# A change to a kernel

A Trainium2 kernel in raw Bass. Each change is traced through the code before it is run; then its result is given, and at the end why.

## The inputs

From the reference program:

~~~python
D_MODEL = 1024
BATCH = 1
SEQ = 256
DEPTH = 2
CHUNK = 64
D_CONV = D_MODEL // 4
CONV_WIDTH = 31
SB_HEAD_DIM = 64
D_SB = D_MODEL // 2
N_SB_HEADS = D_SB // SB_HEAD_DIM
RET_HEAD_DIM = 64
D_RET = D_MODEL // 4
N_RET_HEADS = D_RET // RET_HEAD_DIM
D_MIX = D_CONV + D_SB + D_RET
D_IN_PROJ = 2 * D_CONV + 3 * D_SB + 4 * D_RET
D_FF = ((8 * D_MODEL // 3 + 127) // 128) * 128
Q_BLOCK = 128
ROPE_BASE = 10000.0
EPS = 1e-6
GRID_W = 64
CTX_LEN = 256
N_HEADS = 8
Q_LORA = 384
KV_LORA = 256
QK_NOPE = 64
QK_ROPE = 32
V_HEAD = 64
ATTN_SCALE = (QK_NOPE + QK_ROPE) ** -0.5
HY_WIDTH = 512
HY_EMB = 17
HY_FILTER_HIDDEN = 64
HY_DECAY_MIN = -math.log(1e-2) / 1.5
HY_DECAY_MAX = -math.log(1e-2) / 0.3
D_FF_2 = 2816
N_EXPERTS = 8
TOP_K = 2
N_DENSE = (DEPTH + 1) // 2
N_MOE = DEPTH // 2
KV_START = Q_LORA
HY_START = KV_START + KV_LORA + QK_ROPE
GATE_START = HY_START + 3 * HY_WIDTH
IN_COLS = GATE_START + 2 * D_MODEL
_drawn_inputs = setup_inputs
def setup_inputs(seed=0):
    out = dict(first_inputs(seed))
    for name, value in second_inputs(seed + 1).items():
        if name != "x":
            out[name + "_2"] = value
    return out
def setup_inputs(seed=0):
    import zlib
    import numpy as np
    out = dict(_drawn_inputs(seed))
    spreads = {}
    factors = {'ffn1_norm': 2.791,
     'conv_ln_g': 4.416,
     'conv_ln_b': 5.982,
     'ret_norm_g': 5.092,
     'ffn2_norm': 4.08,
     'ctx_2': 3.856,
     'norm1_g_2': 3.638,
     'norm2_g_2': 4.852,
     'q_norm_g_2': 8.0,
     'kv_norm_g_2': 8.0,
     'w_uk_2': 2.801,
     'hy_short_b_2': 4.221,
     'hy_b1_2': 8.0,
     'hy_b2_2': 5.566,
     'hy_freq_2': 8.0,
     'hy_decay_2': 4.145,
     'final_g_2': 2.843}
    for name, (base, spread) in spreads.items():
        noise = np.random.default_rng([zlib.crc32(name.encode()), seed]).standard_normal(out[name].shape)
        drawn = base * np.exp(spread * noise) if base else spread * noise
        out[name] = __import__('jax').numpy.asarray(drawn.astype(out[name].dtype))
    for name, factor in factors.items():
        out[name] = (out[name] * factor).astype(out[name].dtype)
    return out
~~~

## The kernel

This version passes the check below. Parts that the changes do not touch are left out, as marked.

~~~python
from contextlib import ExitStack
import math
import concourse.bass as bass
from concourse import mybir
import numpy as np
F32 = mybir.dt.float32
F32R = mybir.dt.float32r
ALU = mybir.AluOpType
ACT = mybir.ActivationFunctionType
AX = mybir.AxisListType
T = 256
D = 1024
KT = D // 128
FF = 2816
NF = FF // 128
# ... lines 16 to 23 left out
RAW = 11
SPLIT = 6
FFU = 3 * NF
# ... lines 27 to 33 left out
PER = {
    ("pe", "items"): {"act_to_pe": 3, "dve_to_pe": 16},
    ("act", "items"): {"pe_to_act": 9, "dve_to_act": 1},
    ("dve", "items"): {"pe_to_dve": 2, "act_to_dve": 13, "dve_done": 3},
}
def ffn_order():
    out = []
    for f in range(NF):
        out += [("gate", f), ("up", f)]
        if f >= 2:
            out.append(("down", f - 2))
    return out + [("down", NF - 2), ("down", NF - 1)]
FFN = ffn_order()
AT = {x: i for i, x in enumerate(FFN)}
# ... lines 48 to 50 left out
def item_order():
    order = []
    for g in range(NG):
        order += [(kind, g, j) for kind in ("gate", "up") for j in range(GROUPS[g] // 128)]
# ... lines 55 to 58 left out
class Heard:
    def __init__(self, name, sems):
        self.name = name
        self.seen = {k: 0 for k in sems}
        self.base = {k: 0 for k in sems}
    def next(self, k):
        self.seen[k] += 1
        return self.base[k] + self.seen[k]
    def enter(self, loop, reg):
        per = PER[(self.name, loop)]
        self.keep = (dict(self.seen), dict(self.base))
        for k in self.seen:
            if per.get(k, 0):
                self.base[k] = self.base[k] + self.seen[k] + reg * per[k]
                self.seen[k] = 0
        self.start = dict(self.seen)
    def leave(self, loop, trips):
        per = PER[(self.name, loop)]
        seen, base = self.keep
        got = {k: self.seen[k] - self.start[k] for k in seen if self.seen[k] != self.start[k]}
        assert got == {k: v for k, v in per.items() if v}, (self.name, loop, got)
        for k in seen:
            self.seen[k] = seen[k] + trips * per.get(k, 0)
            self.base[k] = base[k]
def program(nc, A, out):
    with ExitStack() as ctx:
        def sb(name, shape, dt=F32):
            return ctx.enter_context(nc.sbuf_tensor(name, shape, dt))
        def sem(name):
            return ctx.enter_context(nc.semaphore(name))
        raw_at = (nc.sbuf_base + 31) // 32 * 32
        raw = sb("raw", [128, RAW, 1024])
        wlo = nc.alloc_sbuf_tensor_at("wlo", [128, RAW, 1024], F32R, offset=raw_at)
        whi = sb("whi", [128, SPLIT, 1024], F32R)
# ... lines 93 to 100 stand in the diff
        Glo = sb("Glo", [128, KT, T], F32R)
        G = nc.alloc_sbuf_tensor_at("gscratch", [128, 2 * KT * T], F32, offset=g_at)
# ... lines 103 to 108 stand in the diff
        MR = nc.alloc_sbuf_tensor_at("MR", [128, 512], F32, offset=m_at + 20480)
        sgt = nc.alloc_sbuf_tensor_at("sgt", [128, 2, GROUP], F32, offset=m_at)
        hdt = nc.alloc_sbuf_tensor_at("hdt", [128, 2, GROUP], F32, offset=m_at + 4096)
        hgi = nc.alloc_sbuf_tensor_at("hgi", [128, 2, GROUP], F32R, offset=m_at + 28672)
        hgo = nc.alloc_sbuf_tensor_at("hgo", [128, 2, GROUP], F32R, offset=m_at + 32768)
        Yhi = nc.alloc_sbuf_tensor_at("Yhi", [128, D], F32R, offset=m_at + 8192)
        Ylo = nc.alloc_sbuf_tensor_at("Ylo", [128, D], F32R, offset=m_at + 12288)
        route = nc.alloc_sbuf_tensor_at("route", [128, 6, 256], F32, offset=m_at + 16384)
        sel = nc.alloc_sbuf_tensor_at("sel", [128, 2, 128], F32R, offset=m_at + 22528)
        selT = nc.alloc_sbuf_tensor_at("selT", [128, T], F32R, offset=m_at + 23552)
        slots = nc.alloc_sbuf_tensor_at("slots", [128, 2 * NE, 4], F32, offset=m_at + 24576)
        plan = nc.alloc_sbuf_tensor_at("plan", [128, 64], mybir.dt.int32, offset=m_at + 24832)
        now = nc.alloc_sbuf_tensor_at("now", [128, 8], F32, offset=m_at + 25088)
        kplan = sb("kplan", [128, 672])
        ident = sb("ident", [128, 128])
        ones = sb("ones", [128, 128])
        tri = sb("tri", [128, 128])
        blk = sb("blk", [128, 128])
        perm64 = sb("perm64", [128, 128])
        perm96 = sb("perm96", [96, 96])
        selk = sb("selk", [128, 2, 96])
        mask = sb("mask", [128, 128])
        identR = sb("identR", [128, 128], F32R)
        negR = sb("negR", [128, 128], F32R)
        mcos = sb("mcos", [96, T])
        msin = sb("msin", [96, T])
        rows = S[:, 0:640].rearrange("p (a b) -> p a b", b=128)
        PV = sb("PV", [128, 5, 128])
        PL = sb("PL", [128, 96])
        CS = sb("CS", [128, KT, 32])
        MOD = sb("MOD", [128, 2, 48, 2])
        GS = sb("GS", [128, 2, 2, 2, KT])
        R = sb("R", [128, T])
        rt = sb("rt", [128, KT, NE])
        earlier = sb("earlier", [128, NE, NE])
        small = sb("small", [128, 64])
# ... lines 145 to 163 left out
        ACC = ctx.enter_context(nc.psum_tensor("ACC", [128, KT, T], F32))
        W = ctx.enter_context(nc.psum_tensor("W", [128, 4, 512], F32))
        hs = {n: sem(n) for n in ("pe_to_act", "pe_to_dve", "act_to_pe", "act_to_dve", "dve_to_pe",
                                  "dve_to_act", "act_done", "dve_done", "dve_to_pool", "act_to_pool")}
        pe_to_act, pe_to_dve, act_to_pe, act_to_dve, dve_to_pe, dve_to_act, act_done, dve_done = (
            hs[n] for n in ("pe_to_act", "pe_to_dve", "act_to_pe", "act_to_dve", "dve_to_pe", "dve_to_act",
                            "act_done", "dve_done"))
        dve_to_pool, act_to_pool = hs["dve_to_pool"], hs["act_to_pool"]
        landed = [sem(f"landed{s}") for s in range(RAW)]
        weight_high = sem("weight_high")
        weight_split = sem("weight_split")
        weight_used = sem("weight_used")
        consts_in = sem("consts_in")
        vectors_in = sem("vectors_in")
        table_in = sem("table_in")
        stored = sem("stored")
        kept_in = sem("kept_in")
# ... lines 181 to 186 stand in the diff
        z_ready, z_taken, soft, cum_in, cum_ready, cum_taken, w_ready, y_ready, y_high, y_split = (
            sem(n) for n in ("z_ready", "z_taken", "soft", "cum_in", "cum_ready", "cum_taken", "w_ready", "y_ready",
                             "y_high", "y_split"))
        rot_ready, rot_done, ret_ready, ret_decayed, ret_out, ret_y, means, centered, squares, variances = (
            sem(n) for n in ("rot_ready", "rot_done", "ret_ready", "ret_decayed", "ret_out", "ret_y", "means",
                             "centered", "squares", "variances"))
        dev_ready, conv_scaled, ret_scaled, tail_high, tail_split = (
            sem(n) for n in ("dev_ready", "conv_scaled", "ret_scaled", "tail_high", "tail_split"))
        block = ctx.enter_context(nc.Block())
        def cols(w, n0, n, kt=KT):
            return (w[0:kt * 128, n0:n0 + n].rearrange("(k p) n -> p k n", p=128), kt, n)
        def ffn_units(wg, wu, u0, wd):
            us = []
            for kind, f in FFN:
                if kind == "down":
                    us.append((wd[f * 128:(f + 1) * 128, :].rearrange("p (k n) -> p k n", k=KT), KT, 128))
                else:
                    us.append(cols(wg if kind == "gate" else wu, (u0 if kind == "up" else 0) + f * 128, 128))
            return us
        def item_units(wg, wu, wd):
            us = []
            for kind, g, j in ITEM:
                n = GROUPS[g]
                if kind == "down":
                    row = g * GROUP + j * 128
                    us.append((wd[row:row + 128, :].rearrange("p (k n) -> p k n", k=KT), KT, 128))
                else:
                    kt = 1024 // n
                    w = (wg if kind == "gate" else wu)[j * kt * 128:(j + 1) * kt * 128, g * GROUP:g * GROUP + n]
                    us.append((w.rearrange("(k p) n -> p k n", p=128), kt, n))
            return us
# ... lines 218 to 226 left out
        def qkv_units(l, full):
            us = [cols(A["w_uq_2"][l], h * 96, 96, 3) for h in range(8)] if full else []
            us += [cols(A["w_uk_2"][l], j * 128, 128, 2) for j in range(4)]
            return us + [cols(A["w_uv_2"][l], j * 128, 128, 2) for j in range(4)]
        def merge_units(l):
            us = []
            for n in range(KT):
                us += [cols(A["w_in_2"][l], GATE0 + n * 128, 128), cols(A["w_in_2"][l], GATE0 + D + n * 128, 128),
                       cols(A["w_br_attn_2"][l], n * 128, 128, 4), cols(A["w_br_hy_2"][l], n * 128, 128, 4)]
            return us
        def in1_units(l):
# ... lines 238 to 242 left out
            us = [cols(w, a, 128) for a in at]
            us += [cols(w[512 * a:512 * a + 512], 2560, 256, 4) for a in range(2)]
            us += [cols(w, 2816 + 128 * n, 128) for n in range(2)]
            return us + [cols(w[256 * a:256 * a + 256], 1536, 512, 2) for a in range(4)]
# ... lines 247 to 254 left out
        PHASES1 = (("ffn1", FFU), ("in", IN1), ("out", KT), ("ffn2", FFU))
        MIXES = (("c0", 0, True), ("x0", 0, True), ("c1", 1, False), ("x1", 1, True))
        start, sizes = {}, {}
        at = 0
        for l in range(2):
            for name, n in PHASES1:
                start[name, l], sizes[name, l] = at, n
                at += n
        for inst, l, full in MIXES:
            phases = [("ffx", FFU), ("ffc", FFU)] if inst == "c1" else []
            phases += [(inst + "in", 18 if full else 3), (inst + "qkv", 16 if full else 8)]
            phases += [(inst + "merge", 32), (inst + "out", KT)] if full else []
            for name, n in phases:
                start[name], sizes[name] = at, n
# ... lines 269 to 274 stand in the diff
            return W[:, h, :] if h < 4 else ACC[:, 2 * (h - 4):2 * (h - 4) + 2, :].rearrange("p a t -> p (a t)")
        SZ, SE = (S[:, i * 3072:(i + 1) * 3072].rearrange("p (h n) -> p h n", h=8) for i in range(2))
        ACC4 = ACC[:, :, :].rearrange("p (b x) t -> p b (x t)", x=2)
        YT = W[:, :, :].rearrange("p b (x t) -> p (b x) t", x=2)
        RT = TT[:, :, :].rearrange("p (a j) t -> p a j t", a=2)
        DS = SE[:, 0:4, :]
        side = lambda h: slice(h % 2 * 64, h % 2 * 64 + 64)
        def mod_slot(u):
            s = u % MODS
            return S[:, s * 1024:(s + 1) * 1024] if s < 6 else M[:, 2048 + (s - 6) * 1024:2048 + (s - 5) * 1024]
# ... lines 285 to 313 left out
        for inst, l, full in MIXES:
            if inst == "c1":
                LONG += [1024] * (2 * FFU)
# ... lines 317 to 340 left out
        at = 0
# ... lines 342 to 347 left out
        at = 0
# ... lines 349 to 354 left out
        def _(sp):
            def load(g, unit, i=None):
                src, kt, nn = unit
                item = 0 if i is None else i * FFU
                if g >= RAW:
                    sp.wait_ge(weight_used, g - RAW + 1 + item)
                s = g % RAW
                sp.dma_start(raw[:, s, 0:kt * nn].rearrange("p (k n) -> p k n", k=kt), src).then_inc(landed[s], 16)
            def stream(name, units, then={}):
                assert sizes[name] == len(units), name
                for n, unit in enumerate(units):
# ... lines 366 to 419 left out
            with sp.Fori(0, n_items) as i:
                units = expert(i)
                for n in range(RAW, FFU):
                    load(MOE + n, units[n], i)
                units = expert(i + 1)
                for n in range(RAW):
                    load(MOE + FFU + n, units[n], i)
# ... lines 427 to 459 left out
        def _(pe):
            heard = Heard("pe", hs)
            mm = nc.tensor.matmul
            def f32(o, a, b, start=True, stop=True):
                return mm(o, a, b, start=start, stop=stop, skip_group_check=True)
            def mm3(o, wh, wl, xh, xl, start, stop, swap=False):
                for i, (a, b) in enumerate(((wh, xh), (wh, xl), (wl, xh))):
                    if swap:
                        a, b = b, a
                    last = mm(o, a, b, start=start and i == 0, stop=stop and i == 2, skip_group_check=True)
                return last
            def linear(p, units, x, to, token_major=(), by_tile=False, group=None):
                N = len(units)
                for n, (kt, nn) in enumerate(units):
                    if group is not None and n == 2:
                        turn_rows(group, ACC4[:, 0, :])
# ... lines 476 to 478 left out
                    wh, wl = whi[:, (p + n) % SPLIT, :], wlo[:, (p + n) % RAW, :]
                    xh, xl = x(n)
                    parts = [slice(0, T)] if n not in token_major else [slice(0, 128), slice(128, T)]
                    for ts in parts:
                        for k in range(kt):
                            if by_tile and n == 0:
                                pe.wait_ge(dve_to_pe, heard.next("dve_to_pe"))
                            w_h, w_l = wh[:, k * nn:(k + 1) * nn], wl[:, k * nn:(k + 1) * nn]
                            o = W[0:nn, n % 4, 0:T] if len(parts) == 1 else W[:, n % 4, ts]
                            last = mm3(o, w_h, w_l, xh[:, k, ts], xl[:, k, ts], k == 0, k == kt - 1, swap=len(parts) > 1)
                    last.then_inc(weight_used, 1)
                for n in range(max(N - 4, 0), N):
# ... lines 491 to 497 left out
            def modulate(group, k0, k1, o):
                for k in range(k0, k1):
                    for c in range(2):
                        u = 16 * group + 2 * k + c
                        pe.wait_ge(mod_landed[u % MODS], 16 * (u // MODS + 1))
                    for j in range(4):
                        w = mod_slot(16 * group + 2 * k + j // 2)[:, j % 2 * 512:j % 2 * 512 + 512]
                        last = f32(o[32 * j:32 * j + 32, :], CS[:, k, :], w, k == 0, k == KT - 1)
                    last.then_inc(mod_used, 2)
            def turn_rows(group, o):
                pe.wait_ge(rows_ready, group + 1)
                for n in range(4):
                    w = slice(n * 128, (n + 1) * 128)
                    last = nc.tensor.transpose(o[:, w], MR[:, w], ident[:, :])
                last.then_inc(rows_turned, 1)
            def ffn(name, group=None):
# ... lines 514 to 520 stand in the diff
                        pe.wait_ge(dve_to_pe, heard.next("dve_to_pe"))
                        for d in range(KT):
                            w = slice(d * 128, (d + 1) * 128)
                            last = mm3(ACC[:, d, :], wh[:, w], wl[:, w], hhi[:, f % 2, :], hlo[:, f % 2, :],
                                       f == 0 and d % 2 == 0, f == NF - 1)
# ... lines 526 to 537 stand in the diff
                def split(n):
                    pe.wait_ge(weight_split, p + n + 1)
                    return whi[:, (p + n) % SPLIT, :], wlo[:, (p + n) % RAW, :]
                def column(n):
                    wh, wl = split(n)
                    if n >= 4:
                        pe.wait_ge(proj_out, outs + n - 3)
                    for k in range(KT):
                        if n == 0:
                            pe.wait_ge(dve_to_pe, heard.next("dve_to_pe"))
                        w = slice(k * 128, (k + 1) * 128)
                        last = mm3(W[:, n % 4, 0:T], wh[:, w], wl[:, w], Hhi[:, k, :], Hlo[:, k, :], k == 0, k == KT - 1)
                    last.then_inc(weight_used, 1)
                def rows(n, kt, nn, k0):
                    wh, wl = split(n)
                    for a in range(2):
                        ts = slice(a * 128, a * 128 + 128)
                        for k in range(kt):
                            w = slice(k * nn, (k + 1) * nn)
                            last = mm3(W[:, a, 0:nn], wh[:, w], wl[:, w], Hhi[:, k0 + k, ts], Hlo[:, k0 + k, ts],
                                       k0 + k == 0, k0 + k == KT - 1, swap=True)
                    last.then_inc(weight_used, 1)
                def scores(i):
# ... lines 561 to 563 left out
                    for b in range(4):
                        h = 4 * i + b
                        q, k = QK1[side(h), h // 2, :], QK1[side(h), 4 + h // 2, :]
                        f32(ACC4[:, b, 0:256], k[:, 0:128], q, True, False)
                        mm(ACC4[:, b, 0:128], identR[:, :], negR[:, :], start=False, stop=True, skip_group_check=True)
                        f32(ACC4[:, b, 256:384], k[:, 128:256], q[:, 128:256], True, False)
                        last = mm(ACC4[:, b, 256:384], identR[:, :], negR[:, :], start=False, stop=True,
                                  skip_group_check=True)
                    last.then_inc(z_ready, 1)
                def sums(i):
# ... lines 574 to 577 left out
                    for b in range(4):
                        h = 4 * i + b
                        f32(ACC4[:, b, 0:256], tri[:, :], SE[:, h, 0:256], True, False)
                        f32(ACC4[:, b, 128:256], ones[:, :], SE[:, h, 256:384], False, True)
                        last = f32(ACC4[:, b, 256:384], tri[:, :], SE[:, h, 256:384])
                    last.then_inc(cum_ready, 1)
                def values(i):
                    pe.wait_ge(w_ready, 2 * l + i + 1)
                    for b in range(4):
                        h = 4 * i + b
                        v = slice(h * 64, (h + 1) * 64)
# ... lines 589 to 597 left out
                def ret_scores():
                    pe.wait_ge(cum_taken, 2 * l + 2)
                    for h in range(4):
                        q, k = QKR[side(h), h // 2, :], QKR[side(h), 2 + h // 2, :]
                        f32(ACC4[:, h, 0:256], k[:, 0:128], q)
                        last = f32(ACC4[:, h, 256:384], k[:, 128:256], q[:, 128:256])
                    last.then_inc(ret_ready, 1)
                def ret_values():
                    pe.wait_ge(ret_decayed, l + 1)
                    pe.wait_ge(proj_out, outs + 20)
                    for h in range(4):
                        v, at = slice(h * 64, (h + 1) * 64), h // 2 * T
# ... lines 610 to 617 left out
                for n in range(9):
                    if n == 2:
                        turn_rows(3 * l, ACC4[:, 0, :])
# ... lines 621 to 653 left out
                for n, k in enumerate(OUT_ORDER):
                    wh, wl = split(n)
# ... lines 656 to 663 left out
                    last.then_inc(weight_used, 1)
# ... lines 665 to 731 left out
            def mix2(inst, full):
                x = inst[0] == "x"
                norm()
                linear(start[inst + "in"], IN2(full), lambda n: (Hhi, Hlo), to_in2(full), by_tile=True,
                       group=5 if inst == "c0" else None)
# ... lines 737 to 760 left out
            def gather(tok):
                for k in range(KT):
                    for a in range(2):
                        last = mm(GP[:, k, :], tok[:, a, k * 128:(k + 1) * 128], sel[:, a, :], start=a == 0, stop=a == 1,
                                  skip_group_check=True)
                last.then_inc(pe_to_act, 1)
            def scatter(r):
                for d in range(4):
                    for y in (Yhi, Ylo):
                        at = (4 * r + d) * 128
                        last = mm(ACC[:, 4 + d, :], y[:, at:at + 128], selT[:, :], start=y is Yhi, stop=y is Ylo,
                                  skip_group_check=True)
# ... lines 773 to 779 left out
            def item(i):
                pe.wait_ge(act_to_pe, heard.next("act_to_pe"))
                for n, (kind, g, j) in enumerate(ITEM):
# ... lines 783 to 788 left out
                    pe.wait_ge(weight_split, MOE + n + 1 + i * FFU)
                    wh, wl = whi[:, (MOE + n) % SPLIT, :], wlo[:, (MOE + n) % RAW, :]
# ... lines 791 to 805 left out
                    last.then_inc(weight_used, 1)
# ... lines 807 to 865 left out
            for inst, l, full in MIXES:
                if inst == "c1":
                    for name in ("ffx", "ffc"):
                        norm(squared=name == "ffx")
                        ffn(name)
# ... lines 871 to 874 left out
            for a in range(2):
                for k in range(KT):
                    for i, h in enumerate((Hhi, Hlo)):
# ... lines 878 to 881 left out
            for i, h in enumerate((Hhi, Hlo)):
# ... lines 883 to 897 left out
            for c in range(4):
                last = mm(ACC[:, c, :], selT[:, 0:128], selT[:, :], start=c % 2 == 0, stop=True, skip_group_check=True)
# ... lines 900 to 922 left out
        def _(act):
# ... lines 924 to 932 left out
            def upto(n, end=MOE):
                while done[0] < min(n, end):
                    g = done[0]
                    act.wait_ge(landed[g % RAW], 16 * (g // RAW + 1))
                    if g >= SPLIT:
                        act.wait_ge(weight_used, g - SPLIT + 1)
                    A_(whi[:, g % SPLIT, 0:LONG[g]], raw[:, g % RAW, 0:LONG[g]], ACT.Copy).then_inc(weight_high, 1)
                    done[0] += 1
            def linear(p, units, to, evac):
                for n in range(len(units)):
                    upto(p + n + 1 + LEAD)
                    if to(n) == "act":
                        act.wait_ge(weight_used, p + n + 1)
                        evac(n, W[:, n % 4, :]).then_inc(act_to_pe, 1)
            def norm(src, kt=KT, shift=None, dst=None, at=0, after="one", ahead=None, o=W[:, 0, 0:T]):
                if after == "one":
                    act.wait_ge(dve_to_act, heard.next("dve_to_act"))
                for k in range(kt if after != "squared" else 0):
                    if after == "tiles":
                        act.wait_ge(dve_to_act, heard.next("dve_to_act"))
                    A_(TT[:, k, :], src[:, k, :], ACT.Square).then_inc(act_to_pe, 1)
                if ahead is not None:
                    upto(ahead)
                act.wait_ge(pe_to_act, heard.next("pe_to_act"))
                A_(R[:, :], o, ACT.Sqrt, bias=epsc, scale=1.0 / (kt * 128)).then_inc(act_to_dve, 1)
                if dst is not None:
                    for k in range(kt):
                        act.wait_ge(dve_to_act, heard.next("dve_to_act"))
                        A_(dst[:, at + k, :], TT[:, k, :], ACT.Identity,
                           bias=zeroc if shift is None else shift(k)).then_inc(act_to_dve, 1)
            def rows_out(group, o):
                act.wait_ge(mod_used, 16 * group + 16)
                A_(MR[:, :], o, ACT.Copy).then_inc(rows_ready, 1)
            def ffn(p):
                N, at = FFU, AT
                def high(f):
                    act.wait_ge(dve_to_act, heard.next("dve_to_act"))
                    if f >= 2:
                        act.wait_ge(weight_used, p + at[("down", f - 2)] + 1)
                    A_(hhi[:, f % 2, 0:T], hd[:, f % 3, 0:T], ACT.Copy).then_inc(act_to_dve, 1)
# ... lines 973 to 980 stand in the diff
                    upto(p + n + SPLIT + 1)
                high(NF - 1)
                upto(p + N + AHEAD - 1)
            def mix1(l):
                p = start["in", l]
                def evac(n):
                    b = W[:, n % 4, 0:T]
                    if n < 2:
                        return A_(CA[:, n, :], b, ACT.Copy)
# ... lines 990 to 995 left out
                    return A_(GR[:, n - 18, :], b, ACT.Silu)
                def take(i):
                    four = slice(4 * i, 4 * i + 4)
                    act.wait_ge(z_ready, 2 * l + i + 1)
                    A_(SZ[:, four, :], ACC4[:, :, 0:384], ACT.Copy, scale=0.125)
                    A_(SE[:, four, :], ACC4[:, :, 0:384], ACT.Abs, scale=0.125).then_inc(z_taken, 1)
                    act.wait_ge(z_taken, 2 * l + i + 1)
                    link(A_(SE[:, four, :], SE[:, four, :], ACT.Exp, scale=-1.0))
                def soften(i):
                    four = slice(4 * i, 4 * i + 4)
                    A_(SE[:, four, :], SE[:, four, :], ACT.Ln, bias=onec).then_inc(soft, 1)
                def weigh(i):
                    four = slice(4 * i, 4 * i + 4)
                    act.wait_ge(cum_taken, 2 * l + i + 1)
                    A_(SZ[:, four, :], SZ[:, four, :], ACT.Exp).then_inc(w_ready, 1)
                for n in range(IN1):
# ... lines 1012 to 1019 left out
                    if n not in (16, 20, 21, 22):
                        act.wait_ge(weight_used, p + n + 1)
# ... lines 1022 to 1040 left out
                for i in range(2):
                    last = A_(TT[:, i, :], CY[:, i, :], ACT.Silu, bias=PL[:, 28 + i:29 + i])
# ... lines 1043 to 1047 left out
            def out_and_square(p, res):
                def evac(n, b):
                    act.wait_ge(dve_to_act, heard.next("dve_to_act"))
                    return A_(TT[:, n, :], res[:, n, :], ACT.Square)
                linear(p, [(KT, 128)] * KT, lambda n: "act", evac)
            def split_x(src, a, dst, b, n):
                A_(dst[:, b:b + n, :], src[:, a:a + n, :], ACT.Copy).then_inc(act_to_dve, 1)
            def attention(KN):
                for i in range(17):
                    if i < 16:
                        act.wait_ge(dve_to_act, heard.next("dve_to_act"))
                        c = i % 2 * 4
                        A_(P2[:, i % 2, 0:KN], W[:, i % 2, 0:KN], ACT.Exp, bias=small[:, c:c + 1], scale=SCALE,
                           accum_out=small[:, c + 1:c + 2]).then_inc(act_to_dve, 1)
# ... lines 1062 to 1064 left out
            def hyena_filter():
                for _ in range(2):
                    act.wait_ge(dve_to_act, heard.next("dve_to_act"))
                    A_(s_s, u_s, ACT.Sin).then_inc(act_to_pe, 1)
                act.wait_ge(dve_to_act, heard.next("dve_to_act"))
# ... lines 1070 to 1073 left out
                act.wait_ge(dve_to_act, heard.next("dve_to_act"))
# ... lines 1075 to 1087 left out
            def mix2(inst, full, l):
# ... lines 1089 to 1117 left out
                act.wait_ge(dve_to_act, heard.next("dve_to_act"))
# ... lines 1119 to 1124 left out
                for n in range(len(MERGE)):
                    upto(p + n + 1 + LEAD)
                    if to_merge(n) == "act":
                        act.wait_ge(weight_used, p + n + 1)
                        evac_merge(n, W[:, n % 4, :]).then_inc(act_to_pe, 1)
                        if n % 4 == 1:
                            tell("act_to_dve")
                act.wait_ge(dve_to_act, heard.next("dve_to_act"))
                split_x(TT, 0, Hhi, 0, 8)
                out_and_square(start[inst + "out"], X if x else C)
# ... lines 1135 to 1137 left out
            def split_rows():
                act.wait_ge(dve_to_act, heard.next("dve_to_act"))
                A_(Yhi[:, :], Y, ACT.Copy).then_inc(act_to_dve, 1)
            def item(i):
                at = {x: n for n, x in enumerate(ITEM)}
                done = [AHEAD]
                def upto(n):
                    while done[0] < n:
                        g = MOE + done[0]
                        act.wait_ge(landed[g % RAW], 16 * (g // RAW + 1) + i * (16 * (FFU // RAW)))
                        act.wait_ge(weight_used, g - SPLIT + 1 + i * FFU)
                        A_(whi[:, g % SPLIT, :], raw[:, g % RAW, :], ACT.Copy).then_inc(weight_high, 1)
                        done[0] += 1
                def high(g):
                    act.wait_ge(pe_to_act, heard.next("pe_to_act"))
                    A_(hgi[:, g % 2, 0:GROUPS[g]], W[:, 2 * (g % 2), 0:GROUPS[g]], ACT.Copy).then_inc(act_to_dve, 1)
                split_rows()
                for g in range(NG):
                    n = at[("gate", g, GROUPS[g] // 128 - 1)]
                    upto(n + SPLIT)
                    act.wait_ge(weight_used, MOE + n + 1 + i * FFU)
                    if g >= 1:
                        high(g - 1)
                    A_(sgt[:, g % 2, 0:GROUPS[g]], W[:, 2 * (g % 2), 0:GROUPS[g]], ACT.Silu).then_inc(act_to_dve, 1)
# ... lines 1162 to 1167 left out
                n = at[("up", NG - 1, GROUPS[NG - 1] // 128 - 1)]
                upto(n + SPLIT)
                act.wait_ge(pe_to_act, heard.next("pe_to_act"))
                A_(Hhi[:, :, 0:128], GP, ACT.Copy).then_inc(act_to_pe, 1)
                upto(FFU)
                high(NG - 1)
                upto(FFU + 2)
                act.wait_ge(pe_to_act, heard.next("pe_to_act"))
                A_(Hlo[:, :, 0:128], GP, ACT.Copy).then_inc(act_to_pe, 1)
                upto(FFU + AHEAD)
# ... lines 1178 to 1180 left out
            for b in range(4):
                A_(X[:, 2 * b:2 * b + 2, :], ACC[:, 2 * b:2 * b + 2, :], ACT.Copy)
            act.wait_ge(dve_to_act, heard.next("dve_to_act"))
            for i in range(2):
                A_(CS[:, :, i], PV[:, 3, 90 + 8 * i:98 + 8 * i], ACT.Silu)
            act.wait_ge(pe_to_act, heard.next("pe_to_act"))
            for b in range(4):
                A_(C[:, 2 * b:2 * b + 2, :], W[:, b, :].rearrange("p (k t) -> p k t", k=2), ACT.Copy)
            tell("act_to_pe")
            tell("act_done")
            act.wait_ge(act_done, heard.next("act_done"))
            for l in range(2):
                norm(X, dst=Hhi, after="tiles" if l else "one", ahead=start["ffn1", l] + AHEAD)
                if l == 1:
                    rows_out(2, W[:, 3, :])
                ffn(start["ffn1", l])
                norm(X, dst=Hhi, after="tiles", ahead=start["in", l] + AHEAD)
                rows_out(3 * l, W[:, 3, :])
                mix1(l)
                norm(X, dst=Hhi, after="tiles", ahead=start["ffn2", l] + AHEAD, o=ACC[:, 0, :])
                rows_out(3 * l + 1, ACC4[:, 2, :])
                ffn(start["ffn2", l])
            norm(X, after="tiles", ahead=start["c0in"] + AHEAD)
            for inst, l, full in MIXES:
                if inst == "c1":
                    for name, st, src in (("ffx", 0, X), ("ffc", 1, C)):
                        norm(src, shift=lambda k: MOD[:, 0, 24 + k, st:st + 1], dst=Hhi,
                             after="one" if st else "squared")
                        ffn(start[name])
                mix2(inst, full, l)
            norm(X, shift=lambda k: MOD[:, 1, 24 + k, 0:1], dst=Hhi, after="squared")
            act.wait_ge(dve_to_act, heard.next("dve_to_act"))
            A_(route[:, 1, 0:16], route[:, 1, 0:16], ACT.Exp).then_inc(act_to_dve, 1)
            for o, dst in ((W, TOKhi), (ACC, TOKlo)):
                act.wait_ge(pe_to_act, heard.next("pe_to_act"))
                for b in range(4):
                    A_(dst[:, b // 2, b % 2 * 512:b % 2 * 512 + 512],
                       W[:, b, :] if o is W else ACC[:, 2 * b:2 * b + 2, :].rearrange("p k t -> p (k t)"), ACT.Copy)
            tell("act_to_pe")
            for dst in (Hhi, Hlo):
                act.wait_ge(pe_to_act, heard.next("pe_to_act"))
# ... lines 1222 to 1229 left out
            for n in range(AHEAD, RAW):
                act.wait_ge(landed[(MOE + n) % RAW], 16 * ((MOE + n) // RAW + 1) + n_items * (16 * (FFU // RAW)))
            split_rows()
            norm(X)
# ... lines 1234 to 1239 left out
        def _(dve):
# ... lines 1241 to 1259 left out
            def linear(p, units, to, evac, extra=None):
                for n in range(len(units)):
                    upto(p + n + 1 + LEAD)
                    if to(n) == "dve":
                        dve.wait_ge(weight_used, p + n + 1)
                        evac(n, W[:, n % 4, :])
                    if extra is not None:
                        extra(n)
            def norm(src, gain, kt=KT, shift=None, hi=None, lo=None, at=0, to=None, told=False, ahead=None):
                if not told:
                    tell("dve_to_act")
                if ahead is not None:
                    upto(ahead)
                dve.wait_ge(act_to_dve, heard.next("act_to_dve"))
                link(V.reciprocal(R[:, :], R[:, :]))
                def low(k):
                    dve.wait_ge(act_to_dve, heard.next("act_to_dve"))
                    V.scalar_tensor_tensor(lo[:, at + k, :], TT[:, k, :], 0.0 if shift is None else shift(k),
                                           hi[:, at + k, :].bitcast(F32), ALU.add, ALU.subtract).then_inc(dve_to_pe, 1)
                for k in range(kt):
                    ins = V.scalar_tensor_tensor((TT if to is None else to)[:, k, :], src[:, k, :], gain(k), R[:, :],
                                                 ALU.mult, ALU.mult)
                    if hi is not None:
                        ins.then_inc(dve_to_act, 1)
                        if k >= 1:
                            low(k - 1)
                if hi is None:
                    settle()
                else:
                    low(kt - 1)
            def take_rows(group, o):
                l, g = group // 3, group % 3
                dve.wait_ge(rows_turned, group + 1)
                got = o.rearrange("p (n j x) -> p j n x", n=4, j=4)[:, :, :, 0:2]
# ... lines 1294 to 1301 stand in the diff
                                    ALU.subtract).then_inc(dve_to_pe, 1)
# ... lines 1303 to 1317 stand in the diff
                if n < KT - 2:
                    dve.wait_ge(sum_ready, SUMS[name] + n // 2 + 1)
# ... lines 1320 to 1326 stand in the diff
                    if tiles:
                        ins.then_inc(dve_to_act, 1)
            def split_lo(src, a, hi, lo, b, n):
                dve.wait_ge(act_to_dve, heard.next("act_to_dve"))
                return V.tensor_tensor(lo[:, b:b + n, :], src[:, a:a + n, :], hi[:, b:b + n, :].bitcast(F32), ALU.subtract)
            def rotate(dst, src, swapped, cos, sin, tmp):
                V.tensor_tensor(tmp[0], src, cos, ALU.mult)
                link(V.tensor_tensor(tmp[1], swapped, sin, ALU.mult))
                V.tensor_tensor(dst, tmp[0], tmp[1], ALU.add)
            def mix1(l):
                p = start["in", l]
                def tap(n):
# ... lines 1339 to 1342 left out
                    if j == 0:
                        ins = V.tensor_scalar(CY[:, i, :], VP[:, i, 0:T], w, PL[:, 24 + i:25 + i], ALU.mult, ALU.add)
                    else:
                        ins = V.scalar_tensor_tensor(CY[:, i, :], VP[:, i, j:j + T], w, CY[:, i, :], ALU.mult, ALU.add)
                    ins.then_inc(conv_step, 1)
                def softplus(i):
                    four = slice(4 * i, 4 * i + 4)
                    dve.wait_ge(soft, 2 * l + i + 1)
                    V.scalar_tensor_tensor(SE[:, four, :], SZ[:, four, :], 0.0, SE[:, four, :], ALU.max, ALU.add
                                           ).then_inc(cum_in, 1)
                def logits(i):
                    four = slice(4 * i, 4 * i + 4)
                    dve.wait_ge(cum_ready, 2 * l + i + 1)
                    V.tensor_tensor(SZ[:, four, :], SZ[:, four, :], ACC4[:, :, 0:384], ALU.subtract).then_inc(cum_taken, 1)
                def rotate_all():
# ... lines 1358 to 1361 left out
                    V.tensor_tensor(QKR[:, :, :], RT[:, 0, :, :], RT[:, 1, :, :], ALU.add).then_inc(rot_done, 1)
                for n in range(IN1):
                    upto(p + n + 1 + LEAD)
                    if n == 3:
                        take_rows(3 * l, ACC4[:, 0, :])
# ... lines 1367 to 1382 left out
                    if n == 21:
                        dve.wait_ge(ret_ready, l + 1)
                        V.tensor_tensor(DS[:, :, :], ACC4[:, :, 0:384], DR[:, :, :], ALU.mult).then_inc(ret_decayed, 1)
                    if n == 23:
# ... lines 1387 to 1389 left out
                        V.scalar_tensor_tensor(CY[:, :, :], ACC[:, 0:1, :].broadcast_to([128, 2, T]), -1.0 / 256, CY[:, :, :],
                                               ALU.mult, ALU.add).then_inc(centered, 1)
# ... lines 1392 to 1410 left out
                for n in range(KT):
                    summed(("out", l), n)
                    V.tensor_tensor(X[:, n, :], X[:, n, :], YT[:, n, :], ALU.add).then_inc(dve_to_act, 1)
            def attention(KN, OA):
                for i in range(18):
                    c = i % 2 * 4
                    if i < 16:
                        dve.wait_ge(pe_to_dve, heard.next("pe_to_dve"))
                        link(V.tensor_reduce(small[:, c + 2:c + 3], W[:, i % 2, 0:KN], AX.X, ALU.max))
                        V.tensor_scalar(small[:, c:c + 1], small[:, c + 2:c + 3], -SCALE, None, ALU.mult
                                        ).then_inc(dve_to_act, 1)
# ... lines 1422 to 1426 left out
                    if i < 16:
                        dve.wait_ge(act_to_dve, heard.next("act_to_dve"))
# ... lines 1429 to 1432 left out
            def sine_argument(b, o):
# ... lines 1434 to 1438 left out
                V.tensor_scalar(u_s, u_s, PI_BELOW, -PI_BELOW, ALU.min, ALU.max).then_inc(dve_to_act, 1)
            def hyena_filter():
# ... lines 1441 to 1446 left out
                dve.wait_ge(act_to_dve, heard.next("act_to_dve"))
# ... lines 1448 to 1493 left out
            def mix2(inst, full, l):
# ... lines 1495 to 1528 left out
                dve.wait_ge(weight_used, start[inst + "qkv"] + sizes[inst + "qkv"])
# ... lines 1530 to 1541 left out
                def evac_merge(n, b):
                    j = n // 4
                    if n % 4 == 2:
                        dve.wait_ge(act_to_dve, heard.next("act_to_dve"))
# ... lines 1546 to 1554 left out
                split_lo(TT, 0, Hhi, Hlo, 0, 8).then_inc(dve_to_pe, 1)
                def evac_out(n, b):
                    V.scalar_tensor_tensor(res[:, n, :], b[:, 0:T], MOD[:, l, 16 + n, st:st + 1], res[:, n, :],
                                           ALU.mult, ALU.add).then_inc(dve_to_act, 1)
# ... lines 1559 to 1567 left out
            def split_rows():
                dve.wait_ge(act_to_dve, heard.next("act_to_dve"))
# ... lines 1570 to 1576 left out
            def item(i):
                at = {x: n for n, x in enumerate(ITEM)}
                done = [AHEAD]
                def upto(n):
                    while done[0] < n:
                        g = MOE + done[0]
                        dve.wait_ge(weight_high, g + 1 + i * FFU)
# ... lines 1584 to 1586 left out
                def low(g):
                    dve.wait_ge(act_to_dve, heard.next("act_to_dve"))
                    V.tensor_tensor(hgo[:, g % 2, 0:GROUPS[g]], W[:, 2 * (g % 2), 0:GROUPS[g]],
                                    hgi[:, g % 2, 0:GROUPS[g]].bitcast(F32), ALU.subtract).then_inc(dve_to_pe, 1)
                dve.wait_ge(weight_used, MOE + i * FFU)
# ... lines 1592 to 1594 left out
                for g in range(NG):
# ... lines 1596 to 1601 left out
                    dve.wait_ge(act_to_dve, heard.next("act_to_dve"))
                    dve.wait_ge(weight_used, MOE + n + 1 + i * FFU)
# ... lines 1604 to 1672 left out
            V.tensor_tensor(EL, L, small[:, 0:2].unsqueeze(2).broadcast_to([128, 2, NE]), ALU.subtract
                            ).then_inc(dve_to_act, 1)
# ... lines 1675 to 1678 left out
            dve.wait_ge(act_to_dve, heard.next("act_to_dve"))
# ... lines 1680 to 1722 left out
            dve.wait_ge(weight_used, MOE + n_items * FFU)
# ... lines 1724 to 1730 left out
def tables():
# ... lines 1732 to 1768 left out
    gs = -np.sin(w) * 2 / (2 * T)
    gs[0] = alt / (2 * T)
# ... lines 1771 to 1783 left out
def kernel(**inputs):
# ... lines 1785 to 1788 left out
    for name, a in [*inputs.items(), *tables().items()]:
        a = np.ascontiguousarray(a)
        arrays[f"in_{name}"] = a
        A[name] = nc.dram_tensor(f"in_{name}", a.shape, mybir.dt.from_np(a.dtype), kind="ExternalInput").ap()
# ... lines 1793 to 1797 left out
~~~

## The check

Each version is built for the chip and then run in the instruction-level simulator with its race detector on. The run must end, and the outputs must be finite and agree with the reference within bounds. A version can fail by a data race, a semaphore race, a deadlock, NaN or inf, wrong values, a read of memory that it has not written, or a refusal by the build. The simulator fills memory that was never written with NaN and refuses most reads of bytes that still belong to an earlier tile.

## Change 1, to the kernel above

~~~diff
--- before.py
+++ after.py
@@ -93,8 +93,8 @@
         S = sb("scratch", [128, 6144])
         X = sb("X", [128, KT, T])
         C = sb("C", [128, KT, T])
-        Hhi = sb("Hhi", [128, KT, T], F32R)
-        Hlo = sb("Hlo", [128, KT, T], F32R)
+        HB = sb("HB", [128, KT, 2 * T], F32R)
+        Hhi, Hlo = HB[:, :, 0:T], HB[:, :, T:2 * T]
         TT = sb("TT", [128, KT, T])
         g_at = nc.sbuf_base
         Ghi = sb("Ghi", [128, KT, T], F32R)
@@ -103,6 +103,8 @@
         m_at = nc.sbuf_base
         M = sb("M", [128, 42 * 256])
         sg = nc.alloc_sbuf_tensor_at("sg", [128, 2, T], F32, offset=m_at)
+        gs = nc.alloc_sbuf_tensor_at("gs", [128, 2, T], F32, offset=m_at + 2048)
+        us = nc.alloc_sbuf_tensor_at("us", [128, T], F32, offset=m_at + 41 * 1024)
         hd = nc.alloc_sbuf_tensor_at("hd", [128, 3, T], F32, offset=m_at + 38 * 1024)
         hhi = nc.alloc_sbuf_tensor_at("hhi", [128, 2, T], F32R, offset=m_at + 4096)
         hlo = nc.alloc_sbuf_tensor_at("hlo", [128, 2, T], F32R, offset=m_at + 6144)
@@ -181,6 +183,7 @@
         kept_out = sem("kept_out")
         plan_ready = sem("plan_ready")
         sum_ready = sem("sum_ready")
+        halves_taken = sem("halves_taken")
         mod_landed = [sem(f"mod_landed{s}") for s in range(MODS)]
         mod_used, rows_ready, rows_turned = (sem(n) for n in ("mod_used", "rows_ready", "rows_turned"))
         proj_out, conv_step = sem("proj_out"), sem("conv_step")
@@ -269,6 +272,7 @@
                 at += n
         MOE = at
         AHEAD = SPLIT - 1
+        HALVES = {x: NF * i for i, x in enumerate((("ffn1", 0), ("ffn2", 0), ("ffn1", 1), ("ffn2", 1), "ffx", "ffc"))}
         SUMS = {x: 3 * i for i, x in enumerate((("ffn1", 0), ("out", 0), ("ffn2", 0), ("ffn1", 1), ("out", 1),
                                                       ("ffn2", 1), "ffx", "ffc"))}
         def bank(h):
@@ -514,7 +518,7 @@
                 p = start[name]
                 for n, (kind, f) in enumerate(FFN):
                     if group is not None and n == 3:
-                        turn_rows(group, W[:, 3, :])
+                        turn_rows(group, ACC4[:, 0, :])
                     pe.wait_ge(weight_split, p + n + 1)
                     wh, wl = whi[:, (p + n) % SPLIT, :], wlo[:, (p + n) % RAW, :]
                     if kind == "down":
@@ -526,12 +530,16 @@
                             if f == NF - 1 and d in (1, 3, 5):
                                 last.then_inc(sum_ready, 1)
                     else:
-                        o = W[:, f % 3, 0:T] if kind == "gate" else W[:, f % 3, T:2 * T]
+                        o = W[:, 2 * (f % 2) + (kind == "up"), :]
+                        if kind == "gate" and f >= 2:
+                            pe.wait_ge(halves_taken, HALVES[name] + f - 1)
                         for k in range(KT):
                             if n == 0:
                                 pe.wait_ge(dve_to_pe, heard.next("dve_to_pe"))
-                            last = mm3(o, wh[:, k * 128:(k + 1) * 128], wl[:, k * 128:(k + 1) * 128],
-                                       Hhi[:, k, :], Hlo[:, k, :], k == 0, k == KT - 1)
+                            w = slice(k * 128, (k + 1) * 128)
+                            mm(o, wh[:, w], HB[:, k, :], start=k == 0, stop=False, skip_group_check=True)
+                            last = mm(o[:, 0:T], wl[:, w], Hhi[:, k, :], start=False, stop=k == KT - 1,
+                                      skip_group_check=True)
                     last.then_inc(weight_used, 1)
             def mix1(l):
                 p, outs = start["in", l], OUTS * l
@@ -973,8 +981,8 @@
                 upto(p + SPLIT)
                 for f in range(NF):
                     n = at[("up", f)]
-                    act.wait_ge(weight_used, p + n + 1)
-                    A_(sg[:, f % 2, 0:T], W[:, f % 3, 0:T], ACT.Silu).then_inc(act_to_dve, 1)
+                    act.wait_ge(dve_to_act, heard.next("dve_to_act"))
+                    A_(sg[:, f % 2, 0:T], gs[:, f % 2, 0:T], ACT.Silu).then_inc(act_to_dve, 1)
                     upto(p + n + SPLIT - 1)
                     if f >= 1:
                         high(f - 1)
@@ -1294,8 +1302,10 @@
                 bias = PV[:, 2, 48 * l + 16 * g:48 * l + 16 * g + 16].rearrange("p (j n) -> p j n", j=4)
                 link(V.tensor_tensor(MOD[:, l, 16 * g:16 * g + 16, :].rearrange("p (j n) i -> p j n i", j=4), got,
                                      bias.unsqueeze(3).broadcast_to([128, 4, 4, 2]), ALU.add))
-            def hidden(p, group):
-                N, at = FFU, AT
+            def hidden(name, group):
+                p, N, at = start[name], FFU, AT
+                def sum_halves(o, b):
+                    return V.tensor_reduce(o, W[:, b, :].rearrange("p (i t) -> p t i", i=2), AX.X, ALU.add)
                 def low(f):
                     dve.wait_ge(act_to_dve, heard.next("act_to_dve"))
                     V.tensor_tensor(hlo[:, f % 2, 0:T], hd[:, f % 3, 0:T], hhi[:, f % 2, 0:T].bitcast(F32),
@@ -1303,15 +1313,19 @@
                 upto(p + SPLIT)
                 for f in range(NF):
                     n = at[("up", f)]
+                    if group is not None and f == 1:
+                        take_rows(group, ACC4[:, 0, :])
+                    dve.wait_ge(weight_used, p + n)
+                    sum_halves(gs[:, f % 2, 0:T], 2 * (f % 2)).then_inc(dve_to_act, 1)
+                    dve.wait_ge(weight_used, p + n + 1)
+                    sum_halves(us[:, 0:T], 2 * (f % 2) + 1).then_inc(halves_taken, 1)
+                    dve.wait_ge(halves_taken, HALVES[name] + f + 1)
                     dve.wait_ge(act_to_dve, heard.next("act_to_dve"))
-                    V.tensor_tensor(hd[:, f % 3, 0:T], sg[:, f % 2, 0:T], W[:, f % 3, T:2 * T],
-                                    ALU.mult).then_inc(dve_to_act, 1)
+                    V.tensor_tensor(hd[:, f % 3, 0:T], sg[:, f % 2, 0:T], us[:, 0:T], ALU.mult).then_inc(dve_to_act, 1)
                     upto(p + n + SPLIT - 1)
                     if f >= 1:
                         low(f - 1)
                     upto(p + n + SPLIT + 1)
-                    if group is not None and f == 1:
-                        take_rows(group, W[:, 3, :])
                 low(NF - 1)
                 upto(p + N + AHEAD - 1)
             def summed(name, n):
@@ -1320,7 +1334,7 @@
                 else:
                     dve.wait_ge(weight_used, start[name] + sizes[name])
             def ffn(name, gate, res, group=None, tiles=True):
-                hidden(start[name], group)
+                hidden(name, group)
                 for n in range(KT):
                     summed(name, n)
                     ins = V.scalar_tensor_tensor(res[:, n, :], ACC[:, n, :], gate(n), res[:, n, :], ALU.mult, ALU.add)
~~~

### Trace

1. Hunks in order.
- Hhi and Hlo become views of one HB tile [128, 8, 512] F32R (16 KiB per partition, the same total as before).
- gs at m_at+2048 (2 slots of 1 KiB, ending at 4096) and us at m_at+41984 (1 KiB, ending at 43008) are new names inside M.
- A new semaphore halves_taken is added, with a HALVES table of bases 0, 22, 44 and so on.
- In PE ffn, turn_rows moves from W bank 3 to ACC bank 0. Gate f goes to W bank 2(f%2), up f to bank 2(f%2)+1, with a 512-wide moving operand and a wait on halves_taken.
- In ACT ffn, Silu reads gs after a dve_to_act wait instead of reading PSUM after weight_used.
- In DVE hidden, two tensor_reduce sums fill gs and us, take_rows moves earlier, and hd is sg times us. The ffn caller now passes name.

2. Space and addresses. M is 42*256*4 = 43008 bytes. sg takes 0..2047, gs 2048..4095, hhi 4096..6143, hlo 6144..8191, hd 38912..41983, us 41984..43007. Nothing overlaps among the ffn tiles. Modulation slots in M start at element 2048, byte 8192. MODS is in left-out lines, so a top slot reaching us cannot be settled here.

3. The matmul. `mm(o, wh[:, w], HB[:, k, :], ...)` has 512 output columns in fp32, exactly one 2 KiB bank, which is the PSUM limit. With k=0, start clears the bank's bits and writes all 512 columns; the second matmul adds wl·hi into columns 0..255. Columns 256..511 collect wh·lo. The two halves add up to the former three products. The arithmetic holds.

4. The reduction. `W[:, b, :].rearrange("p (i t) -> p t i", i=2)` gives [128, 256, 2], reduced over the last axis to [128, 256] fp32 in SBUF. VectorE has one PSUM input and no PSUM write, which is legal.

5. Could PE overwrite a W bank still being read? Gate f≥2 waits for HALVES+f-1. us(f-2) brings the count to HALVES+f-1, and gs(f-2) is earlier on the same engine. Gate 2 waits for 1 (us0 done), gate 21 waits for 20 (us19 done). Both banks of f-2 are free. The bases follow program order: ffn1/0, ffn2/0, ffn1/1, ffn2/1, ffx, ffc, 22 each. `dve.wait_ge(weight_used, p + n)` with n the up index means the gate is complete, and PE is then on the neighbouring bank. This closes.

6. Does ACC bank 0 serve turn_rows safely? FFN begins gate0, up0, gate1, up1 (n=3), gate2, up2, down0 (n=6). The transposes are issued at n=3. take_rows runs on DVE in trip f=1 before low(0), and down0 waits for low(0)'s dve_to_pe, so ACC bank 0 has been read. The ffn2 norm reads ACC[:, 0, :] on ACT before rows_out increments rows_ready, which turn_rows waits for. In ffn1 of layer 1, rows_out reads W bank 3, and up1, the first write to bank 3, comes after turn_rows' wait. No conflict appears.

7. Does ACT's new wait name the right increment? Heard.next only counts waits, so producer and consumer orders must agree. DVE's dve_to_act increments within hidden, counted from phase entry, are `sum_halves(gs...)` and the `hd` multiply in each trip:
- gs0 = 1, hd0 = 2, gs1 = 3, hd1 = 4, gs2 = 5, hd2 = 6.
low(f) increments only dve_to_pe, and us increments only halves_taken.

8. ACT's waits in program order: trip 0 has Silu0 = 1 and no high. Trip 1 has Silu1 first, = 2, then high(0) = 3. Trip 2 has Silu2 = 4, high(1) = 5. The last trip f=21 has Silu21 = 42, high(20) = 43, and the tail high(21) = 44. The totals agree at 44 each, so none of these waits asks for more than DVE adds. The individual values differ: Silu1 needs gs1, which is increment 3, and waits for 2, which is hd0. Silu2 needs 5 and waits for 4; Silu21 needs 43 and waits for 42.

9. Could another wait order Silu1 after gs1? Between Silu0 and Silu1 ACT runs upto(p+6), then upto(p+8), whose last unit g=p+7 waits for weight_used p+2, only up0 complete. gs1 itself waits for weight_used p+3 and is issued on DVE after hd0. The former `act.wait_ge(weight_used, p + n + 1)` was removed, and would in any case order PE, not DVE. ACT upto does not wait on a DVE increment later than hd0 in the printed lines. Hence `A_(sg[:, f % 2, 0:T], gs[:, f % 2, 0:T], ACT.Silu)` at f=1 reads gs slot 1 with nothing ordering it against DVE's write.

10. The other side: high(0) waits for 3, which covers hd0 at 2, so it is safe. DVE's act_to_dve waits run hd0=1, hd1=2, low0=3, hd2=4, low1=5 against ACT's Silu0=1, Silu1=2, high0=3, Silu2=4, high1=5, which match. Rewriting gs[f%2] at f=2 comes after hd1, which waited for Silu1. us is rewritten after hd in DVE order, and its read is guarded by `dve.wait_ge(halves_taken, HALVES[name] + f + 1)`.

11. What the simulator meets. In the first ffn1, once hd0 is done, ACT may read gs slot 1 at once, while DVE still has `upto(...)` splits and its weight_used wait before gs1. The bytes may then be unwritten (NaN) or stale, so wrong data is a possible companion symptom. Unordered read and write of gs slot 1 exists on every schedule.

12. Left-out lines using Hhi and Hlo as merged views cannot be judged; printed uses index per k or slice three dimensions and stay valid with the 512 row pitch.

13. Weighing: the off-by-one pairing in dve_to_act is certain in each ffn from f=1 on. The forecast is a data race between ACT's Silu read of gs and DVE's tensor_reduce write. A NaN or never-written read from the same cause ranks second, and a build refusal over unseen views ranks behind.

Verdict before the run: it fails with a data race (chance of passing: 3 in 100).

### Result

The version read memory that it had not written, or went out of bounds.

~~~text
RuntimeError: Attempt to read data for sbuf tensor gs_52 (id: 19) accessed memory that's uninitialized
~~~

## Trying a fix

Step 9: `gs_52` is the tile `gs`, whose slot 1 Silu1 reads after count 2, `hd0`, though `gs1` is count 3. ACT must take the `hd` count before the `gs` count; moving the wait out of `high` keeps both `dve_to_act` and `act_to_dve` orders.

~~~diff
--- before.py
+++ after.py
@@ -975,5 +975,4 @@
                 N, at = FFU, AT
                 def high(f):
-                    act.wait_ge(dve_to_act, heard.next("dve_to_act"))
                     if f >= 2:
                         act.wait_ge(weight_used, p + at[("down", f - 2)] + 1)
@@ -983,4 +982,6 @@
                     n = at[("up", f)]
                     act.wait_ge(dve_to_act, heard.next("dve_to_act"))
+                    if f >= 1:
+                        act.wait_ge(dve_to_act, heard.next("dve_to_act"))
                     A_(sg[:, f % 2, 0:T], gs[:, f % 2, 0:T], ACT.Silu).then_inc(act_to_dve, 1)
                     upto(p + n + SPLIT - 1)
@@ -988,4 +989,5 @@
                         high(f - 1)
                     upto(p + n + SPLIT + 1)
+                act.wait_ge(dve_to_act, heard.next("dve_to_act"))
                 high(NF - 1)
                 upto(p + N + AHEAD - 1)
~~~

Silu0 waits for 1, Silu1 for 3, Silu21 for 43 and the tail `high(21)` for 44, so every read follows its write and the total stays 44. DVE issues `hd(f-1)` before `gs(f)`, so the earlier wait closes no cycle. What remains is a hidden fault: left-out uses of the `HB` views, of the last kilobyte of `M`, or of ACC bank 0. Passing is likelier than not. Chance of passing: 77 in 100.

The patched version failed with a data race.

~~~text
RaceCondition: Single-core race (core 0)
WRITE(us_53) without proper synchronization with prior op READ(us_53) which is DVE instruction #46, but this WRITE is only synchronized with DVE instructions through #45.
Prior Instruction I-24688 : DVE TensorTensor wait:S[act_to_dve]>=10 out=[dt.float32@hd_54_set:[[768, 128], [1, 256]]] in=[dt.float32@sg_51_set:[[512, 128], [1, 256]], dt.float32@us_53_set:[[256, 128], [1, 256]]] op=AluOpType.mult  update:S[dve_to_act]++1
Current Instruction I-24696 : DVE TensorReduce wait:S[weight_used]>=4 out=[dt.float32@us_53_set:[[256, 128], [1, 256]]] in=[dt.float32@W_set+1536:[[2048, 128], [1, 256], [256, 2]]] op=AluOpType.add axis=AxisListType.X  update:S[halves_taken]++1
~~~

### A second try, on top of the first

The first fault is gone and a hidden one shows. The prior TensorTensor is `hd0`, which reads `us_53` and waits for `act_to_dve` 10: the norm's nine, then Silu0. The current TensorReduce is `us1`: `weight_used` 4 is up 1, offset 1536 is W bank 3. `us` has one slot, and the change's `sum_halves(us...)` rewrites it without any DVE wait covering instruction 46, `hd0`; queue order alone does not count, so step 10's "rewritten after hd in DVE order" is not enough. A repair can make DVE wait for `hd(f-1)` before `us(f)`. Silu f follows ACT's wait for `gs(f)`, an increment after `hd(f-1)`, so taking the existing `act_to_dve` wait before the sum supplies it without a new count. The `gs`, `sg` and `hd` slots already have such chains.

~~~diff
--- before.py
+++ after.py
@@ -1321,7 +1321,7 @@
                     sum_halves(gs[:, f % 2, 0:T], 2 * (f % 2)).then_inc(dve_to_act, 1)
                     dve.wait_ge(weight_used, p + n + 1)
+                    dve.wait_ge(act_to_dve, heard.next("act_to_dve"))
                     sum_halves(us[:, 0:T], 2 * (f % 2) + 1).then_inc(halves_taken, 1)
                     dve.wait_ge(halves_taken, HALVES[name] + f + 1)
-                    dve.wait_ge(act_to_dve, heard.next("act_to_dve"))
                     V.tensor_tensor(hd[:, f % 3, 0:T], sg[:, f % 2, 0:T], us[:, 0:T], ALU.mult).then_inc(dve_to_act, 1)
                     upto(p + n + SPLIT - 1)
~~~

For f of 1 or more, `us(f)` now follows Silu f, which waited for 2f+1 increments and so for `hd(f-1)`. Silu f needs only `gs(f)`, issued earlier, so no cycle arises and the order of `act_to_dve` counts stays the same. The remaining risk is a further hidden hazard in later phases, from the `HB` views or from `us` at the end of `M`; passing is likelier. Chance of passing: 80 in 100.

The patched version passed the check.

The run confirms both patches together, the second on top of the first; the patched version was not run on a chip. The reads of `gs` now follow their writes, and `us` is rewritten after its last read. The second patch adds more order than needed: the sum into `us` waits for Silu f, though only `hd(f-1)` has to be finished, so it gives up the overlap of that sum with Silu f. The first try placed what might remain in left-out uses, but the race on `us` stood in printed lines. The second try's "Silu f needs only `gs(f)`" leaves out that Silu f waits for `hd(f-1)` too; both are issued before the moved wait, so there is still no cycle.

## Why change 1 failed

The rule that decides is in the code: a wait for a count is met by whichever increment reaches it. Before the change, Silu read W directly behind its own `weight_used` count, and `dve_to_act` carried the `hd` increments alone in this loop, so `high` took them in order.

The second rule comes from the race report: between two VectorE compute instructions the checker takes a rewrite as ordered after a read only where a wait or an explicit drain covers that read. Before the change `hd` read W, and there was no `us` to rewrite.

A chip would be exposed to the first fault too: the Trainium skill's architecture page says engines synchronise only through semaphores, so Silu could take stale bytes (not run). For the rewrite of `us` the runs show only the checker's rule, not that a chip would meet the fault.

The trace in hindsight. The counts of steps 7 to 9 hold. Step 13 ranked "a data race" first and the never-written read second. Step 11 had noted that the bytes "may then be unwritten (NaN)", but did not ask which the simulator meets first. Step 9's own numbers point to the answer: ACT is released by `weight_used` p+2 and hd0, while the first write of slot 1 needs p+3. That slot has no earlier writer under that name.

Step 10 closed the `us` rewrite by "DVE order", adding that the read is guarded by the `halves_taken` wait. That wait orders the read after its own write. It does not order the next trip's write after hd0's read, and the run after the first try reported exactly that. In the patched version the wait for Silu f stands before the sum, and Silu f comes after ACT's wait for `hd(f-1)`.

To carry over. When a second kind of increment is added to a counted semaphore, list producer increments and consumer waits in program order and compare each value, since equal totals prove nothing. If the early wait guards a buffer's first use, a never-written read may stop the run before any race is reported. For each slot that is rewritten, find the wait that covers its last read, directly or through a chain of waits, or on one engine an explicit drain; this check asks for one of them also when two VectorE compute instructions do both.
